# A change to a kernel

A Trainium2 kernel in raw Bass. Each change is traced through the code before it is run; then its result is given, and at the end why.

## The inputs

From the reference program:

~~~python
D_MODEL = 2048
BATCH = 1
SEQ = 512
DEPTH = 1
CHUNK = 64
D_CONV = 1024
CONV_WIDTH = 3
CONV_GROUPS = 16
D_SSM = 1024
SSM_GROUP = 16
N_SSM_GROUPS = D_SSM // SSM_GROUP
SSM_STATE = 64
DT_MIN = 1e-3
DT_MAX = 1e-1
N_EXPERTS = 16
N_EXPERT_GROUPS = 4
EXPERTS_PER_GROUP = N_EXPERTS // N_EXPERT_GROUPS
TOP_K = 2
D_FF = 1024
ROW_BLOCK = 128
LN_EPS = 1e-5
ALPHA = (2 * DEPTH) ** 0.25
BETA = (8 * DEPTH) ** -0.25
D_IN_PROJ = 3 * D_CONV + D_SSM + 2 * D_MODEL
kernel_name = "hybrid_conv_s5_moe_deepnorm"
~~~

The reference program's inputs, by name, type and shape:

~~~text
x: float32 [1, 512, 2048]
in_g: float32 [2048]
in_b: float32 [2048]
w_in: float32 [1, 2048, 8192]
conv_w: float32 [1, 3, 1024]
w_out_a: float32 [1, 1024, 2048]
ssm_a_re: float32 [1, 64, 64]
ssm_a_im: float32 [1, 64, 64]
ssm_log_dt: float32 [1, 64]
ssm_b_re: float32 [1, 64, 64, 16]
ssm_b_im: float32 [1, 64, 64, 16]
ssm_c_re: float32 [1, 64, 16, 64]
ssm_c_im: float32 [1, 64, 16, 64]
ssm_d: float32 [1, 1024]
w_glu: float32 [1, 1024, 4096]
w_o: float32 [1, 2048, 2048]
ln1_g: float32 [1, 2048]
ln1_b: float32 [1, 2048]
ln2_g: float32 [1, 2048]
ln2_b: float32 [1, 2048]
w_router: float32 [2048, 16]
b_router: float32 [16]
w_gate: float32 [1, 16, 2048, 1024]
w_up: float32 [1, 16, 2048, 1024]
w_down: float32 [1, 16, 1024, 2048]
~~~

## The kernel

This version passes the check below. Parts that the changes do not touch are left out, as marked.

~~~python
import math
import numpy as np
import concourse.bass as bass
from concourse import mybir
from contextlib import ExitStack
F32 = mybir.dt.float32
F32R = mybir.dt.float32r
I32 = mybir.dt.int32
BF16 = mybir.dt.bfloat16
ALU = mybir.AluOpType
ACT = mybir.ActivationFunctionType
AX = mybir.AxisListType
P = 128
T = 512
D = 2048
# ... lines 16 to 18 left out
G, H, N = 64, 16, 64
E, EG, EP = 16, 4, 4
F = 1024
EPS = 1e-5
ALPHA = 2.0 ** 0.25
TT = T // P
KD = D // P
# ... lines 26 to 29 left out
NCH = T // STEP
GG = G // 2
HG = GG // 2
N_U, N_CONV, N_OA, N_G, N_GLU, N_WO = 8, 24, 8, 32, 16, 16
# ... lines 34 to 38 left out
Q_WO = Q_GLU + N_GLU
Q_MOE = Q_WO + N_WO
PB = 24
NBLK = E + (2 * T - E) // P
# ... lines 43 to 45 left out
RM = 4
# ... lines 47 to 53 left out
class Link:
    def __init__(self, eng, sem):
        self.eng, self.sem, self.n = eng, sem, 0
    def go(self, ins):
        self.n += 1
        ins.then_inc(self.sem, 1)
    def wait(self):
        self.eng.wait_ge(self.sem, self.n)
    def link(self, ins):
        self.go(ins)
        self.wait()
# ... lines 65 to 68 left out
def tokens_by(pe, o, x_hi, x_lo, w_hi, w_lo, first, last):
    pe.matmul(o, lhsT=x_hi, rhs=w_hi, start=first, stop=False)
    pe.matmul(o, lhsT=x_lo, rhs=w_hi, start=False, stop=False)
    return pe.matmul(o, lhsT=x_hi, rhs=w_lo, start=False, stop=last)
def build_trunk(nc, x, in_g, in_b, w_in, conv_w, w_out_a, ssm_a_re, ssm_a_im, ssm_log_dt,
# ... lines 74 to 76 left out
    with ctx:
# ... lines 78 to 88 left out
        mx_hi = at("mx_hi", [P, KD, T], 64, F32R)
        mx_lo = at("mx_lo", [P, KD, T], 96, F32R)
# ... lines 91 to 109 left out
        W = at("W", [P, 2, HG, STEP + 1, H], 128)
# ... lines 111 to 129 left out
        x1 = at("x1", [P, TT, D], 128)
        lng1 = at("lng1", [P, D], 160)
        lnb1 = at("lnb1", [P, D], 168)
        x1T = at("x1T", [P, 2, KD, P], 176)
        lgT = at("lgT", [E, TT, P], 192)
        wr = at("wr", [P, KD, E], 196)
# ... lines 136 to 140 left out
        brb = at("brb", [P, E], 198)
        eio = at("eio", [P, 3, E], 198.125)
        gio = at("gio", [P, EG], 198.375)
        R = at("R", [P, 24, TT, E], 198.5)
# ... lines 145 to 147 left out
        xg_hi = at("xg_hi", [P, KD, P], 104, F32R)
        xg_lo = at("xg_lo", [P, KD, P], 112, F32R)
# ... lines 150 to 156 left out
        xr = at("xr", [P, TT, D], 0)
        lng2 = at("lng2", [P, D], 128)
        lnb2 = at("lnb2", [P, D], 136)
# ... lines 160 to 168 left out
        ident = small("ident", [P, P])
# ... lines 170 to 173 left out
        mv = small("mv", [P, TT, 2])
        rstd = small("rstd", [P, TT])
        nmr = small("nmr", [P, TT])
        tmp4 = small("tmp4", [P, TT])
        bst = small("bst", [P, TT, 4, 6])
        tab = small("tab", [P, 32], I32)
# ... lines 180 to 183 left out
        ahead = small("ahead", [P, 4])
        zeros = small("zeros", [P, NBLK + 1], I32)
        tokid = small("tokid", [P, TT], I32)
        assert base + place[0] * KB <= nc.sbuf_usable_end, (base + place[0] * KB, nc.sbuf_usable_end)
# ... lines 188 to 193 stand in the diff
        sg_d = nc.dram_tensor("sg_d", [2 * D, T], F32).ap()
        kp_d = nc.dram_tensor("kp_d", [GG, 2, H, 15 * H], F32).ap()
        y_d = nc.dram_tensor("y_d", [DS, STEP, NCH], F32).ap()
        x1_d = nc.dram_tensor("x1_d", [T, D], F32).ap()
        tok_d = nc.dram_tensor("tok_d", [(NBLK + 1) * P, 1], I32).ap()
        yb_d = nc.dram_tensor("yb_d", [NBLK * P, D], F32).ap()
        def sem(name):
            return ctx.enter_context(nc.semaphore(name))
# ... lines 202 to 205 left out
        s_used = sem("piece_used")
# ... lines 207 to 218 left out
        s_sq = sem("root_ready")
        s_rs = sem("row_scale_ready")
        s_xn = sem("rows_normalised")
        s_xm = sem("rows_scaled")
        s_rows = [sem(f"rows_ready{i}") for i in range(TT)]
# ... lines 224 to 238 left out
        s_bst = sem("ln1_statistics")
# ... lines 240 to 260 left out
        s_ysl = sem("ys_lo_ready")
        s_gin = sem("glu_inputs_loaded")
        s_sgt = sem("glu_gate_ready")
        s_gm = sem("mixed_ready")
# ... lines 265 to 270 stand in the diff
        s_x1c = sem("x1T_copied")
        s_log = sem("logits_done")
        s_lgt = sem("logits_copied")
        s_lgx = sem("logits_transposed")
        s_lgc = sem("logits_taken")
# ... lines 276 to 294 left out
        s_out = sem("output_stored")
# ... lines 296 to 300 left out
        def piece_rows(w, k0, nk, c0, nc_):
            return w[k0 * P:(k0 + nk) * P, bass.ds(c0, nc_)].rearrange("(k p) n -> p k n", p=P)
# ... lines 303 to 307 left out
        def _(sp):
            for t in range(TT):
                sp.dma_start(xin[:, t, :], x[0, t * P:(t + 1) * P, :]).then_inc(s_x[t], 16)
            def load(q, s, nk, src):
                sp.wait_ge(s_lo, q - RAW + 1)
                sp.dma_start(raw_v(s, nk), src).then_inc(s_raw[s], 16)
# ... lines 314 to 316 left out
            sp.dma_start(nat[:, 0, :], ssm_a_re[0].rearrange("(g r) n -> g (r n)", r=2)).then_inc(s_prm, 16)
            sp.dma_start(nat[:, 1, :], ssm_a_im[0].rearrange("(g r) n -> g (r n)", r=2)).then_inc(s_prm, 16)
            sp.dma_start(ldt[:], ssm_log_dt[0].rearrange("(g r) -> g r", r=2)).then_inc(s_ldt, 16)
            for c, b_ in enumerate((ssm_b_re, ssm_b_im)):
                sp.dma_start(braw[:, c, :, :], b_[0].rearrange("(g r) n h -> (r n) g h", r=2)).then_inc(s_prm, 16)
# ... lines 322 to 325 left out
            sp.dma_start(dnat[:], ssm_d[0].rearrange("(g q) -> g q", q=2 * H)).then_inc(s_prm, 16)
            sp.dma_start(cwn[:], conv_w[0].rearrange("w (a p) -> (w a) p", p=P)).then_inc(s_prm, 16)
            sp.wait_ge(s_const, 4)
            sp.dma_start(tok_d.rearrange("(p b) o -> p (b o)", p=P), zeros[:]).then_inc(s_zero, 16)
# ... lines 330 to 335 left out
            with sp.Fori(0, N_G // RAW) as r:
# ... lines 337 to 341 left out
            with sp.Fori(0, N_WO // RAW) as r:
                for i in range(RAW):
                    load(Q_WO + r * RAW + i, i, 4, piece_rows(w_o2, 4 * i, 4, r * 512, 512))
            def expert_piece(i, e):
# ... lines 346 to 351 left out
                if not isinstance(row, int):
                    row = sp.snap(row)
                return rows[bass.ds(row, 2 * P), c:c + 1024].rearrange("(k p) n -> p k n", p=P)
            def load_expert(q, i, e):
                s = i % RAWM
                if q is not None:
                    sp.wait_ge(s_lo, q - RAWM + 1)
                sp.dma_start(expert_raw(s).rearrange("p (k n) -> p k n", k=2), expert_piece(i % PB, e))\
                  .then_inc(s_rawm[s], 16)
            for i in range(RAW):
                load_expert(Q_MOE + i + RAWM - RAW, i, 0)
            sp.wait_ge(s_x1t, 4 * TT)
            sp.wait_ge(s_x1o, 16 * TT)
            for i in range(RAW, RAWM):
                load_expert(None, i, 0)
            def this_block(b, e):
                for i in range(RAWM, PB):
                    load_expert(Q_MOE + b * PB + i, i, e)
            def next_block(b, e):
                for i in range(PB, PB + RAWM):
                    load_expert(Q_MOE + b * PB + i, i, e)
            with sp.Fori(0, E - 1) as b:
                this_block(b, b)
                next_block(b, b + 1)
            sp.wait_ge(s_tab, 1)
            blocks = sp.value_load(tab[0:1, NBLK + 1:NBLK + 2], min_val=E, max_val=NBLK)
# ... lines 378 to 385 stand in the diff
                    sp.dma_start(xr[:, i, :], x1_d[i * P:(i + 1) * P, :]).then_inc(s_xr[i], 16)
# ... lines 387 to 392 stand in the diff
            lk.link(pool.memset(ident[:], 0.0))
            pool.affine_select(out=ident[:], in_=ident[:], compare_op=ALU.not_equal, fill=1.0, base=0,
                               pattern=[[-1, P]], channel_multiplier=1).then_inc(s_const, 1)
            pool.memset(zeros[:], 0).then_inc(s_const, 1)
            pool.memset(zrow[:], 0.0).then_inc(s_const, 1)
# ... lines 398 to 403 stand in the diff
                add_shift(xin, lnb, t, t + 1)
            pool.wait_ge(s_ldt, 16)
            pool.tensor_copy(nat[:, 2, :].rearrange("g (r n) -> g r n", r=2),
                             ldt[:].unsqueeze(2).to_broadcast([GG, 2, N])).then_inc(s_nat, 1)
            for t in range(TT):
                pool.wait_ge(s_rows[t], 1)
# ... lines 410 to 458 left out
            with pool.Fori(0, 8) as j:
                pool.wait_ge(s_gm, j + 2)
                for n, (src, row) in enumerate(((ya_d, j * UC), (sg_d, j * UC), (sg_d, j * UC + D))):
                    pool.dma_start(gin[:, n, :, :], src[bass.ds(row, UC), :]
                                   .rearrange("(c p) t -> p c t", p=P)).then_inc(s_gin, 16)
            pool.wait_ge(s_used, Q_WO)
            pool.wait_ge(s_x0o, 16 * TT)
            pool.dma_start(x1[:], x0_d.rearrange("(t p) d -> p t d", p=P)).then_inc(s_res, 16)
            pool.dma_start(lng1[:], ln1_g[0].partition_broadcast(P)).then_inc(s_lnp[1], 16)
            pool.dma_start(lnb1[:], ln1_b[0].partition_broadcast(P)).then_inc(s_lnp[1], 16)
            pool.dma_start(wr[:], w_router.rearrange("(k p) e -> p k e", p=P)).then_inc(s_lnp[1], 16)
            pool.dma_start(brb[:], b_router.partition_broadcast(P)).then_inc(s_lnp[1], 16)
            pool.wait_ge(s_gm, 10)
            pool.wait_ge(s_ml, 8)
            lk.link(pool.iota(RI[:, 0, 0:NOVER + 1], pattern=[[1, NOVER + 1]], base=0, channel_multiplier=0))
# ... lines 474 to 480 stand in the diff
                for k in range(2):
                    pool.indirect_dma_start(
                        out=tok_d[:, :], out_offset=bass.IndirectOffsetOnAxis(ap=dest[:, t, k:k + 1], axis=0),
# ... lines 484 to 486 left out
            def gather(b):
# ... lines 488 to 491 left out
                pool.indirect_dma_start(
                    out=xg[:], out_offset=None, in_=x1_d[:, :],
                    in_offset=bass.IndirectOffsetOnAxis(ap=bidx[:], axis=0)).then_inc(s_xg, 16)
# ... lines 495 to 498 left out
            blocks = pool.value_load(tab[0:1, NBLK + 1:NBLK + 2], min_val=E, max_val=NBLK)
            for b in range(E, NBLK):
                with pool.If(blocks > b):
                    gather(b + 1)
            pool.wait_ge(s_used, blocks * PB + Q_MOE)
            pool.wait_ge(s_x1o, blocks * 32 + 16 * TT)
# ... lines 505 to 507 left out
            for t in range(TT):
                for k in range(2):
                    pool.indirect_dma_start(
                        out=yg[:, t, k, :], out_offset=None, in_=yb_d[:, :],
# ... lines 512 to 520 stand in the diff
            act.dma_start(lnb[:], in_b.partition_broadcast(P)).then_inc(s_lnp[0], 16)
            def root(n):
                act.wait_ge(s_var, n + 1)
            def normalise(buf, t, n):
                act.wait_ge(s_rs, n)
                act.activation(buf[:, t, :], buf[:, t, :], ACT.Identity, bias=nmr[:, t:t + 1],
                               scale=rstd[:, t:t + 1]).then_inc(s_xn, 1)
            def rows_hi(t):
                for b in range(4):
                    act.wait_ge(s_tr, 4 * t + b + 1)
                    act.activation(xT_hi[:, 4 * b:4 * b + 4, t * P:(t + 1) * P],
                                   sets[t % 2][:, b, :].rearrange("p (k n) -> p k n", k=4), ACT.Copy)\
                       .then_inc(s_trh, 1)
                act.dma_start(x0_d[t * P:(t + 1) * P, :], xin[:, t, :]).then_inc(s_x0o, 16)
            def hi(q, s, whi_=whi, r=RD):
                act.wait_ge(s_raw[s], raw_count(q, s))
                if not isinstance(q, int) or q >= r:
                    act.wait_ge(s_used, q - r + 1)
                act.activation(whi_[:, s % r, :], raw[:, s, :], ACT.Copy).then_inc(s_hi, 1)
            def hi_expert(b, i):
                act.wait_ge(s_rawm[i % RAWM], b * (16 * PB // RAWM) + 16 * (i // RAWM + 1))
                act.wait_ge(s_used, b * PB + (Q_MOE + i - RM + 1))
                act.activation(mhi[:, i % RM, :], expert_raw(i % RAWM), ACT.Copy).then_inc(s_hi, 1)
# ... lines 544 to 546 left out
            act.activation(ahead[:, 2:3], ident[:, 0:1], ACT.Copy).then_inc(s_yb, 1)
            for t in range(TT):
                root(t)
                act.activation(tmp4[:, t:t + 1], rstd[:, t:t + 1], ACT.Sqrt).then_inc(s_sq, 1)
                normalise(xin, t, t + 1)
# ... lines 552 to 558 left out
            def leave(rows, view_out, view_in, func, buf, earlier, stored):
# ... lines 560 to 564 left out
                act.dma_start(rows, buf).then_inc(stored, 16)
            def after(m):
# ... lines 567 to 569 left out
                if m < Q_U:
                    i, part = divmod(n, 3)
                    if part == 0:
                        act.wait_ge(s_used, m + 1)
                        act.wait_ge(s_cm, i)
                        act.activation(cx[:], dn[:, 2 * (n % 2):2 * (n % 2) + 2, :], ACT.Copy).then_inc(s_cx, 1)
                    if part == 2:
# ... lines 577 to 579 left out
                        act.activation(pa_hi[:, 2 * i:2 * i + 2, :], ct[:], ACT.Copy).then_inc(s_pah, 1)
                elif m < Q_OA:
                    i = n - 12
                    act.wait_ge(s_used, m + 1)
# ... lines 584 to 588 left out
                elif m < Q_G:
                    j = m - Q_OA
                    act.wait_ge(s_used, m + 1)
# ... lines 592 to 594 left out
                else:
                    j = n - 24
                    act.wait_ge(s_used, m + 1)
# ... lines 598 to 600 left out
            def c_ready():
                act.wait_ge(s_ctr, 1)
                for c in range(2):
                    for a in range(2):
                        for r in range(2):
                            rows = slice(r * N, (r + 1) * N)
                            last = act.activation(
# ... lines 608 to 610 left out
                            last.then_inc(s_cc, 1)
            def v_ready(half, c):
# ... lines 613 to 616 left out
                for b in range(4):
                    act.activation(V[:, c, 4 * b:4 * b + 4, :], ex[:, b, :], ACT.Copy).then_inc(s_v, 1)
            def chunk_inputs(half):
                act.wait_ge(s_bu, half + 1)
                for c in range(2):
                    for b in range(2):
                        act.activation(S[:, c, 8 * b:8 * b + 8, :], ex[:, 2 * c + b, :], ACT.Copy).then_inc(s_s, 1)
# ... lines 624 to 630 left out
            for q in range(Q_GLU):
# ... lines 632 to 639 left out
                if q >= Q_G:
                    half, rel = divmod(q - Q_G, 16)
# ... lines 642 to 651 left out
            for k in range(8):
                act.activation(ys_hi[:, k, :].rearrange("p (n j) -> p j n", j=STEP),
                               yraw[:, k, :].rearrange("p (j n) -> p j n", j=STEP), ACT.Copy).then_inc(s_ysh, 1)
# ... lines 655 to 658 left out
            with act.Fori(0, 4) as r:
                for i in range(2):
# ... lines 661 to 664 left out
                    act.wait_ge(s_used, j * 2 + (Q_GLU + 2))
                    act.wait_ge(s_gm, j + 2)
                    act.activation(sgt[:], (dn, ex)[i][:, 2:4, :], ACT.Sigmoid).then_inc(s_sgt, 1)
                    act.wait_ge(s_gm, j + 3)
                    act.activation(mx_hi[:, bass.ds(2 * j, 2), :], gm[:], ACT.Copy).then_inc(s_mh, 1)
            with act.Fori(0, 3) as r:
                for i in range(4):
# ... lines 672 to 688 stand in the diff
                    act.wait_ge(s_x1t, 4 * t + n + 1)
# ... lines 690 to 699 stand in the diff
                act.wait_ge(s_xt, n * 2 + half + 1)
                for c in range(2):
                    k = 8 * half + 4 * c
                    act.activation(xg_hi[:, k:k + 4, :], banks[:, c, :].rearrange("p (k n) -> p k n", k=4),
                                   ACT.Copy).then_inc(s_xh, 1)
            def block_half_out(b, half):
                cols = slice(1024 * half, 1024 * (half + 1))
                act.activation(ybl[:, cols].rearrange("p (c n) -> p c n", c=2), ex[:, 2 * half:2 * half + 2, :],
                               ACT.Copy).then_inc(s_yb, 1)
                act.wait_ge(s_yb, b * 2 + 2 + half)
                act.dma_start(yb_d[bass.ds(b * P, P), cols], ybl[:, cols]).then_inc(s_x1o, 16)
            def this_block(b):
                for i in range(RM, PB):
                    hi_expert(b, i)
                    if i == 11:
                        act.wait_ge(s_used, b * PB + (Q_MOE + 8))
                        act.wait_ge(s_hm, b * 2 + 1)
                        for c in range(2):
                            act.activation(sil[:, c * 512:(c + 1) * 512], dn[:, c, :], ACT.Silu)\
                               .then_inc(s_sil, 1)
                    if i == 19:
                        for c in range(2):
                            act.wait_ge(s_ht, b * 2 + c + 1)
                            act.activation(h_hi[:, 4 * c:4 * c + 4, :],
                                           dn[:, 2 + c, :].rearrange("p (k n) -> p k n", k=4), ACT.Copy)\
# ... lines 725 to 728 left out
                act.wait_ge(s_used, b * PB + (Q_MOE + 20))
                act.wait_ge(s_x1o, b * 32 + 16 * TT)
                block_half_out(b, 0)
            def next_block(b):
                for i in range(PB, PB + RM):
                    hi_expert(b, i)
            def block_out(b):
                act.wait_ge(s_used, b * PB + (Q_MOE + 24))
                block_half_out(b, 1)
            block_rows_hi(0, 0)
            block_rows_hi(0, 1, ex)
            with act.Fori(0, E - 1) as b:
                this_block(b)
                next_block(b)
                block_out(b)
            act.wait_ge(s_tab, 1)
            blocks = act.value_load(tab[0:1, NBLK + 1:NBLK + 2], min_val=E, max_val=NBLK)
# ... lines 746 to 766 stand in the diff
            link = lk.link
            tt, ts, stt = dve.tensor_tensor, dve.tensor_scalar, dve.scalar_tensor_tensor
            def lo(q, s, whi_=whi, wlo_=wlo, r=RD):
                dve.wait_ge(s_hi, q + 1)
                tt(wlo_[:, s % r, :], raw[:, s, :], whi_[:, s % r, :].bitcast(F32), ALU.subtract).then_inc(s_lo, 1)
            def lo_expert(b, i):
                dve.wait_ge(s_hi, b * PB + (Q_MOE + i + 1))
                tt(mlo[:, i % RM, :], expert_raw(i % RAWM), mhi[:, i % RM, :].bitcast(F32), ALU.subtract)\
                    .then_inc(s_lo, 1)
            def stats(buf, t):
                for c in range(4):
                    lk.go(dve.bn_stats(bst[:, t, c, :], buf[:, t, c * 512:(c + 1) * 512]))
                lk.wait()
                link(dve.bn_aggr(mv[:, t, :], bst[:, t, :, :]))
            def row_scale(sl, n):
                ts(rstd[:, sl], mv[:, sl, 1], EPS, None, ALU.add).then_inc(s_var, 1)
                dve.wait_ge(s_sq, n)
                link(dve.reciprocal(nmr[:, sl], tmp4[:, sl]))
                link(tt(tmp4[:, sl], rstd[:, sl], nmr[:, sl], ALU.mult))
                link(tt(tmp4[:, sl], tmp4[:, sl], nmr[:, sl], ALU.mult))
                link(ts(tmp4[:, sl], tmp4[:, sl], -0.5, 1.5, ALU.mult, ALU.add))
                link(tt(rstd[:, sl], nmr[:, sl], tmp4[:, sl], ALU.mult))
                stt(nmr[:, sl], mv[:, sl, 0], -1.0, rstd[:, sl], ALU.mult, ALU.mult).then_inc(s_rs, 1)
            def scale_rows(buf, gain, t, n):
                dve.wait_ge(s_xn, n)
                tt(buf[:, t, :], buf[:, t, :], gain[:], ALU.mult).then_inc(s_xm, 1)
            def shift_rows(buf, shift, t, n):
                dve.wait_ge(s_xm, n)
                tt(buf[:, t, :], buf[:, t, :], shift[:], ALU.add).then_inc(s_rows[t], 1)
            def rows_lo(t):
                for b in range(4):
                    dve.wait_ge(s_trh, 4 * t + b + 1)
                    tt(xT_lo[:, 4 * b:4 * b + 4, t * P:(t + 1) * P],
                       sets[t % 2][:, b, :].rearrange("p (k n) -> p k n", k=4),
# ... lines 801 to 844 left out
            def parameters_1():
# ... lines 846 to 848 left out
                dve.tensor_copy(dgv[:], ex[0:2 * H, 0, 3 * GG:4 * GG]).then_inc(s_pcp, 1)
                dve.tensor_copy(cw[:], ex[:, 0, 4 * GG:4 * GG + 24].rearrange("p (w a) -> p a w", w=3)).then_inc(s_pcp, 1)
# ... lines 851 to 906 left out
            def times_a(dst, src, half, op, done=None):
# ... lines 908 to 912 left out
                lk.wait()
# ... lines 914 to 924 left out
            def w_steps(half, steps, done=None):
                for d in steps:
                    if d == 0:
# ... lines 928 to 930 left out
                        lk.wait()
                    else:
                        times_a(W[:, :, :, d, :], W[:, :, :, d - 1, :], half, ALU.subtract, done)
            def block_diagonal(half):
# ... lines 935 to 938 left out
                lk.wait()
# ... lines 940 to 942 left out
            def advance(half, power, dst, src, nb, done=None):
# ... lines 944 to 951 left out
                lk.wait()
# ... lines 953 to 966 left out
            def pad_k(half):
# ... lines 968 to 972 left out
                lk.wait()
                tt(kpd[:, :, 7, :], kpd[:, :, 7, :], dsk[:, half * HG:(half + 1) * HG, :], ALU.add)\
                    .then_inc(s_kp, 1)
            def conv_after(m):
# ... lines 977 to 979 left out
                if part == 1:
                    dve.wait_ge(s_cx, i + 1)
                    dve.wait_ge(s_used, m + 1)
                    tt(cv[:, :, 2:], b2, cx[:], ALU.mult).then_inc(s_cm, 1)
                    dve.wait_ge(s_cm, i + 1)
                    for k in range(CONV_WIDTH):
# ... lines 986 to 990 left out
                        lk.wait()
                if part == 2:
                    dve.wait_ge(s_used, m + 1)
# ... lines 994 to 998 left out
            for q in range(Q_GLU):
# ... lines 1000 to 1014 left out
                if q >= Q_G:
                    half, rel = divmod(q - Q_G, 16)
                    if rel == 1:
# ... lines 1018 to 1020 left out
                        else:
                            dve.wait_ge(s_used, Q_G)
# ... lines 1023 to 1058 left out
            with dve.Fori(0, 4) as r:
                for i in range(2):
# ... lines 1061 to 1067 left out
                    tt(gm[:], (dn, ex)[i][:, 0:2, :], sgt[:], ALU.mult).then_inc(s_link, 1)
# ... lines 1069 to 1074 left out
                    tt(mx_lo[:, bass.ds(2 * j, 2), :], gm[:], mx_hi[:, bass.ds(2 * j, 2), :].bitcast(F32),
# ... lines 1076 to 1078 left out
            def residual(c, banks):
                for t in range(TT):
                    stt(x1[:, t, bass.ds(c * 512, 512)], x1[:, t, bass.ds(c * 512, 512)], ALPHA,
                        banks[:, t, :], ALU.mult, ALU.add).then_inc(s_wof, 1)
                dve.wait_ge(s_wof, c * 4 + 4)
                for t in range(TT):
                    dve.bn_stats(bst[:, t, bass.ds(c, 1), :].rearrange("p o s -> p (o s)"),
                                 x1[:, t, bass.ds(c * 512, 512)]).then_inc(s_bst, 1)
            def wo_chunk(c, banks):
                dve.wait_ge(s_used, Q_WO + 4 * c + 4)
                residual(c, banks)
            dve.wait_ge(s_res, 16)
            for c in range(3):
                for i in range(4):
                    lo(Q_WO + 4 * c + i + 2, (i + 2) % RAW)
# ... lines 1094 to 1110 stand in the diff
                return R[:, i, :, :]
            def rg(i):
                return R[:, i, :, :].rearrange("p t (g e) -> p t g e", e=EP)
            def rs(i):
                return R[:, i, :, 0:EG]
            def over_e(ap):
                return ap.unsqueeze(3).to_broadcast([P, TT, EG, EP])
            def over_16(ap):
                return ap.unsqueeze(2).to_broadcast([P, TT, E])
# ... lines 1120 to 1126 stand in the diff
            link(tt(rv(0), rv(0), over_16(one), ALU.subtract))
            exp_of(rv(2), rv(0), rv(3), rv(4), rv(5), rv(6))
            link(dve.tensor_reduce(one, rv(2), AX.X, ALU.add))
            link(dve.reciprocal(one, one))
# ... lines 1131 to 1139 left out
            link(stt(rv(10), rv(8), -2.0, rv(2), ALU.mult, ALU.add))
# ... lines 1141 to 1147 left out
            lk.go(tt(rg(16), rg(8), over_e(rs(15)), ALU.mult))
            lk.go(tt(rg(17), rg(12), over_e(rs(15)), ALU.mult))
            lk.wait()
# ... lines 1151 to 1156 left out
            for k, i in enumerate((7, 11)):
                link(dve.tensor_reduce(R[:, 19, :, 0], rs(i), AX.X, ALU.add))
                link(tt(wts[:, :, k], R[:, 19, :, 0], one, ALU.mult))
            dve.wait_ge(s_rnk, 1)
            link(dve.tensor_copy(R[:, 20, :, :], dn[:, 3, 0:TT * E].rearrange("p (t e) -> p t e", t=TT)))
            cnt, ov, inc, kk = R[:, 21, 0, :], R[:, 21, 1, :], R[:, 21, 2, :], R[:, 21, 3, :]
            link(dve.tensor_copy(cnt, dn[:, 3, TT * E:(TT + 1) * E]))
            link(ts(ov, cnt, float(P), None, ALU.is_gt))
            for m in (2, 3):
                link(stt(ov, cnt, float(m * P), ov, ALU.is_gt, ALU.add))
            link(dve.tensor_tensor_scan(inc, ones[:], ov, 0.0, ALU.mult, ALU.add))
            link(tt(kk, inc, ov, ALU.subtract))
# ... lines 1169 to 1177 left out
            dve.tensor_copy(dest[:], R[:, 19, :, 0:2]).then_inc(s_dst, 1)
            link(tt(ovk[:], inc.unsqueeze(1).to_broadcast([P, NOVER + 1, E]),
                    ovn[:].unsqueeze(2).to_broadcast([P, NOVER + 1, E]), ALU.is_le))
            link(dve.tensor_reduce(R[:, 23, 0, 0:NOVER + 1], ovk[:], AX.X, ALU.add))
            link(ts(R[:, 23, 0, 0:NOVER + 1], R[:, 23, 0, 0:NOVER + 1], float(E - 1), None, ALU.min))
            lk.go(dve.tensor_copy(tab[:, 0:E], eio[:, 0, :]))
            lk.go(dve.tensor_copy(tab[:, E:NBLK + 1], R[:, 23, 0, 0:NOVER + 1]))
            lk.wait()
            ts(tab[:, NBLK + 1:NBLK + 2], inc[:, E - 1:E], float(E), None, ALU.add).then_inc(s_tab, 1)
            def block_rows_lo(n, half, banks=dn):
                for c in range(2):
                    dve.wait_ge(s_xh, n * 4 + 2 * half + c + 1)
                    k = 8 * half + 4 * c
                    tt(xg_lo[:, k:k + 4, :], banks[:, c, :].rearrange("p (k n) -> p k n", k=4),
                       xg_hi[:, k:k + 4, :].bitcast(F32), ALU.subtract).then_inc(s_xl, 1)
            def this_block(b):
                for i in range(RM, PB):
                    lo_expert(b, i)
                    if i == 18:
                        dve.wait_ge(s_used, b * PB + (Q_MOE + 16))
                        for c in range(2):
                            dve.wait_ge(s_sil, b * 2 + c + 1)
                            tt(hid[:, c * 512:(c + 1) * 512], sil[:, c * 512:(c + 1) * 512], dn[:, 2 + c, :],
                               ALU.mult).then_inc(s_hm, 1)
                    if i == 19:
                        for c in range(2):
                            dve.wait_ge(s_hh, b * 2 + c + 1)
                            tt(h_lo[:, 4 * c:4 * c + 4, :], dn[:, 2 + c, :].rearrange("p (k n) -> p k n", k=4),
# ... lines 1206 to 1209 left out
            def next_block(b):
                for i in range(PB, PB + RM):
                    lo_expert(b, i)
            block_rows_lo(0, 0)
            block_rows_lo(0, 1, ex)
            with dve.Fori(0, E - 1) as b:
                this_block(b)
                next_block(b)
            blocks = dve.value_load(tab[0:1, NBLK + 1:NBLK + 2], min_val=E, max_val=NBLK)
# ... lines 1219 to 1236 stand in the diff
            for t in range(TT):
                pe.wait_ge(s_rows[t], 1)
                for b in range(4):
                    if t >= 2:
                        pe.wait_ge(s_trl, 4 * (t - 2) + b + 1)
                    for k in range(4):
                        mm = pe.transpose(sets[t % 2][:, b, k * P:(k + 1) * P],
                                          xin[:, t, (4 * b + k) * P:(4 * b + k + 1) * P], ident[:])
                    mm.then_inc(s_tr, 1)
            def three(o, w, wl, r_, rl, first, last):
                pe.matmul(o, lhsT=w, rhs=r_, start=first, stop=False)
                pe.matmul(o, lhsT=w, rhs=rl, start=False, stop=False)
                return pe.matmul(o, lhsT=wl, rhs=r_, start=False, stop=last)
            def unit_piece(q, s, par, rhs, k0, first, last, banks=dn):
# ... lines 1251 to 1254 left out
                for k in range(8):
                    for c in range(2):
                        cs = slice(c * P, (c + 1) * P)
                        mm = three(banks[:, 2 * par + c, :], h[:, k, cs], l[:, k, cs],
                                   hi_[:, k0 + k, :], lo_[:, k0 + k, :], first and k == 0, last and k == 7)
                mm.then_inc(s_used, 1)
# ... lines 1261 to 1270 left out
            def parameter_transposes():
# ... lines 1272 to 1274 left out
                for i in range(3):
                    pe.transpose(ex[:, 0, i * GG:(i + 1) * GG], nat[:, i, :], ident[0:GG, 0:GG])
                pe.transpose(ex[0:2 * H, 0, 3 * GG:4 * GG], dnat[:], ident[0:GG, 0:GG])
                mm = pe.transpose(ex[:, 0, 4 * GG:4 * GG + 24], cwn[:], ident[0:24, 0:24])
                mm.then_inc(s_ptr, 1)
            def c_transposes():
                pe.wait_ge(s_pcp, 3)
                for c in range(2):
                    for a in range(8):
                        mm = pe.transpose(ex[:, 2 * c + a // 4, (a % 4) * P:(a % 4 + 1) * P],
                                          cnat[:, c, a, :, :].rearrange("p o n -> p (o n)"), ident[:])
                mm.then_inc(s_ctr, 1)
            def vt_transposes(half, c):
# ... lines 1288 to 1295 left out
                for g in range(HG):
                    mm = pe.transpose(ex[:, g // 4, (g % 4) * P:(g % 4 + 1) * P],
                                      VT[:, c, g, :, :].rearrange("p i h -> p (i h)"), ident[:])
                mm.then_inc(s_vtr, 1)
            def chunk_inputs(half):
                pe.wait_ge(s_u, 16 * 8 * (half + 1))
                pe.wait_ge(s_v, 8 * (half + 1))
                for c in range(2):
                    for g in range(HG):
                        for r in range(2):
                            slot = c * HG + g
                            mm = pe.matmul(ex[r * N:(r + 1) * N, slot // 8, (slot % 8) * NCH:(slot % 8 + 1) * NCH],
                                           lhsT=V[:, c, g, r * N:(r + 1) * N], rhs=U[:, 2 * g + r, :],
                                           start=True, stop=True)
                mm.then_inc(s_bu, 1)
            def kernels(half):
                pe.wait_ge(s_w, half + 1)
                pe.wait_ge(s_s, 4 * (half + 1))
                for g in range(HG):
                    for c in range(2):
                        mm = pe.matmul(ex[0:2 * H, g // 4, (g % 4) * P:(g % 4 + 1) * P],
# ... lines 1317 to 1319 left out
                mm.then_inc(s_k, 1)
            def outputs(half):
# ... lines 1322 to 1324 left out
                for g in range(HG):
                    for r in range(2):
# ... lines 1327 to 1329 left out
                        for c in range(2):
                            mm = pe.matmul(o[:, 1:], lhsT=W[rows, c, g, 1:, :].rearrange("p d h -> p (d h)"),
                                           rhs=S[rows, c, g, 0:NCH - 1], start=False, stop=(c == 1))
                mm.then_inc(s_y, 1)
            pe.wait_ge(s_trl, 16)
            for q in range(Q_GLU):
# ... lines 1336 to 1349 left out
                if q >= Q_G:
                    half, rel = divmod(q - Q_G, 16)
# ... lines 1352 to 1363 left out
            with pe.Fori(0, 4) as r:
                for i in range(2):
# ... lines 1366 to 1370 left out
                    unit_piece(q, (2 * i) % RAW, 0, (ys_hi, ys_lo), 0, True, True, (dn, ex)[i])
                    unit_piece(q + 1, (2 * i + 1) % RAW, 1, (ys_hi, ys_lo), 0, True, True, (dn, ex)[i])
            pe.wait_ge(s_ml, 7)
            for c in range(4):
                banks = (dn, ex)[c % 2]
                if c == 1:
                    pe.wait_ge(s_gm, 10)
                if c >= 2:
                    pe.wait_ge(s_wof, 4 * (c - 1))
                for i in range(4):
                    q = Q_WO + 4 * c + i
                    h = whi[:, q % RD, :].rearrange("p (k n) -> p k n", k=4)
                    l = wlo[:, q % RD, :].rearrange("p (k n) -> p k n", k=4)
# ... lines 1384 to 1409 stand in the diff
                            logits_transpose(t - 2)
                        if t >= 1:
                            router(t - 1)
# ... lines 1413 to 1419 stand in the diff
            router(TT - 1)
            logits_transpose(TT - 1)
            pe.wait_ge(s_const2, 2)
            pe.wait_ge(s_msk, 1)
            for t in range(TT + 1):
                o = dn[:, 3, t * E:(t + 1) * E]
                for t_ in range(t):
                    mm = pe.matmul(o, lhsT=onesb[:], rhs=mask[:, t_, :], start=(t_ == 0), stop=(t_ == t - 1 and t == TT))
                if t < TT:
                    mm = pe.matmul(o, lhsT=tri[:], rhs=mask[:, t, :], start=(t == 0), stop=True)
            mm.then_inc(s_rnk, 1)
            def rows_transpose(n, half, banks=dn):
                if half == 0:
                    pe.wait_ge(s_xg, n * 16 + 16)
                elif banks is dn:
                    pe.wait_ge(s_xl, n * 4 + 2)
                for k in range(8):
                    mm = pe.transpose(banks[:, k // 4, (k % 4) * P:(k % 4 + 1) * P],
                                      xg[:, (8 * half + k) * P:(8 * half + k + 1) * P], ident[:])
                mm.then_inc(s_xt, 1)
            def expert_matmuls(q, s, banks, xh, xl, k0, first, last):
                h = mhi[:, s % RM, :].rearrange("p (k n) -> p k n", k=2)
                l = mlo[:, s % RM, :].rearrange("p (k n) -> p k n", k=2)
                pe.wait_ge(s_lo, q + 1)
                for k in range(2):
                    for c in range(2):
                        cs = slice(c * 512, (c + 1) * 512)
                        mm = tokens_by(pe, banks[c], xh[:, k0 + k, :], xl[:, k0 + k, :], h[:, k, cs], l[:, k, cs],
                                       first and k == 0, last and k == 1)
                mm.then_inc(s_used, 1)
            def expert_piece(b, i):
                q = Q_MOE + b * PB + i
                i = i % PB
                if i < 16:
                    banks = [dn[:, 2 * (i // 8) + c, :] for c in range(2)]
                    expert_matmuls(q, i % RM, banks, xg_hi, xg_lo, 2 * (i % 8), i % 8 == 0, i % 8 == 7)
                else:
                    banks = [ex[:, 2 * ((i - 16) // 4) + c, :] for c in range(2)]
                    expert_matmuls(q, i % RM, banks, h_hi, h_lo, 2 * (i % 4), i % 4 == 0, i % 4 == 3)
            def this_block(b):
# ... lines 1460 to 1463 left out
                for c in range(2):
                    pe.wait_ge(s_hm, b * 2 + c + 2)
                    for k in range(4):
                        mm = pe.transpose(dn[:, 2 + c, k * P:(k + 1) * P],
                                          hid[:, (4 * c + k) * P:(4 * c + k + 1) * P], ident[:])
                    mm.then_inc(s_ht, 1)
# ... lines 1470 to 1476 left out
            def next_block(b):
                pe.wait_ge(s_xl, b * 4 + 8)
                for i in range(PB, PB + 3):
                    expert_piece(b, i)
            pe.wait_ge(s_dst, 1)
            rows_transpose(0, 0)
            rows_transpose(0, 1, ex)
# ... lines 1484 to 1487 left out
            with pe.Fori(0, E - 1) as b:
                this_block(b)
                next_block(b)
            pe.wait_ge(s_tab, 1)
            blocks = pe.value_load(tab[0:1, NBLK + 1:NBLK + 2], min_val=E, max_val=NBLK)
# ... lines 1493 to 1500 stand in the diff
def kernel(**inputs):
    import numpy as _np
    import concourse.bacc as _bacc
# ... lines 1504 to 1515 left out
~~~

## The check

Each version is built for the chip and then run in the instruction-level simulator with its race detector on. The run must end, and the outputs must be finite and agree with the reference within bounds. A version can fail by a data race, a semaphore race, a deadlock, NaN or inf, wrong values, a read of memory that it has not written, or a refusal by the build. The simulator fills memory that was never written with NaN and refuses most reads of bytes that still belong to an earlier tile.

## Change 1, to the kernel above

~~~diff
--- before.py
+++ after.py
@@ -188,6 +188,7 @@
         dn = ctx.enter_context(nc.psum_tensor("dn", [P, 4, 512], F32))
         ex = ctx.enter_context(nc.psum_tensor("ex", [P, 4, 512], F32))
         sets = (ex, dn)
+        sets1 = (dn, ex)
         x0_d = nc.dram_tensor("x0_d", [T, D], F32).ap()
         u_d = nc.dram_tensor("u_d", [DS, STEP, NCH], F32).ap()
         ya_d = nc.dram_tensor("ya_d", [D, T], F32).ap()
@@ -265,6 +266,7 @@
         s_mh = sem("mixed_hi")
         s_ml = sem("mixed_lo")
         s_wof = sem("w_o_banks_free")
+        s_wt = sem("w_o_tile_done")
         s_res = sem("residual_loaded")
         s_x1o = sem("x1_then_blocks_stored")
         s_x1t = sem("x1_transposed")
@@ -378,8 +380,8 @@
             with sp.Fori(E - 1, NBLK) as b:
                 with sp.If(b < blocks):
                     this_block(b, sp.value_load(tab[0:1, bass.ds(b, 1)], min_val=0, max_val=E - 1))
-                with sp.If(b < blocks - 1):
-                    next_block(b, sp.value_load(tab[0:1, bass.ds(b + 1, 1)], min_val=0, max_val=E - 1))
+                    with sp.If(b < blocks - 1):
+                        next_block(b, sp.value_load(tab[0:1, bass.ds(b + 1, 1)], min_val=0, max_val=E - 1))
             for i in range(TT + 2):
                 sp.wait_ge(s_lo, blocks * PB + (Q_MOE - RAWM + i + 1))
                 if i < TT:
@@ -387,6 +389,10 @@
                 else:
                     sp.dma_start((lng2, lnb2)[i - TT][:], (ln2_g, ln2_b)[i - TT][0].partition_broadcast(P))\
                       .then_inc(s_lnp[2], 16)
+            for t in range(TT):
+                sp.wait_ge(s_rows[t], 3)
+                sp.dma_start(out[0, t * P:(t + 1) * P, :], xr[:, t, :]).then_inc(s_out, 16)
+            sp.wait_ge(s_out, 16 * TT)
         @block.gpsimd
         def _(pool):
             lk = Link(pool, s_plink)
@@ -398,6 +404,10 @@
             pool.iota(tokid[:], pattern=[[P, TT]], base=0, channel_multiplier=1).then_inc(s_const, 1)
             def add_shift(buf, shift, t, n):
                 pool.wait_ge(s_xm, n)
+                pool.tensor_tensor(buf[:, t, :], buf[:, t, :], shift[:], ALU.add).then_inc(s_rows[t], 1)
+            def scale_shift(buf, gain, shift, t, n):
+                pool.wait_ge(s_xn, n)
+                lk.link(pool.tensor_tensor(buf[:, t, :], buf[:, t, :], gain[:], ALU.mult))
                 pool.tensor_tensor(buf[:, t, :], buf[:, t, :], shift[:], ALU.add).then_inc(s_rows[t], 1)
             pool.wait_ge(s_lnp[0], 32)
             for t in range(2):
@@ -474,7 +484,7 @@
             pool.tensor_copy(ovn[:], RI[:, 0, 0:NOVER + 1]).then_inc(s_const2, 1)
             pool.wait_ge(s_lnp[1], 64)
             for t in (1, 3):
-                add_shift(x1, lnb1, t, TT + t + 1)
+                scale_shift(x1, lng1, lnb1, t, TT + t + 1)
             pool.wait_ge(s_zero, 16)
             pool.wait_ge(s_dst, 1)
             for t in range(TT):
@@ -512,9 +522,7 @@
                         in_offset=bass.IndirectOffsetOnAxis(ap=back[:, t, k:k + 1], axis=0)).then_inc(s_yr[t], 16)
             pool.wait_ge(s_lnp[2], 32)
             for t in range(3):
-                pool.wait_ge(s_xn, 2 * TT + t + 1)
-                lk.link(pool.tensor_tensor(xr[:, t, :], xr[:, t, :], lng2[:], ALU.mult))
-                pool.tensor_tensor(xr[:, t, :], xr[:, t, :], lnb2[:], ALU.add).then_inc(s_rows[t], 1)
+                scale_shift(xr, lng2, lnb2, t, 2 * TT + t + 1)
         @block.scalar
         def _(act):
             act.dma_start(lng[:], in_g.partition_broadcast(P)).then_inc(s_lnp[0], 16)
@@ -672,17 +680,10 @@
                     hi(Q_WO + 4 * r + i + 2, (i + 2) % RAW)
             hi(Q_WO + 14, 2)
             hi(Q_WO + 15, 3)
-            act.wait_ge(s_used, Q_MOE)
-            for i in range(RM):
-                hi_expert(0, i)
-            root(TT)
-            act.activation(tmp4[:], rstd[:], ACT.Sqrt).then_inc(s_sq, 1)
-            for t in range(TT):
-                normalise(x1, t, TT + 1)
             def logits_out(t):
                 act.wait_ge(s_log, t + 1)
-                act.activation(lgT[:, t, :], sets[t % 2][0:E, 0, 0:P], ACT.Copy).then_inc(s_lgt, 1)
-            for t in range(TT):
+                act.activation(lgT[:, t, :], sets1[t % 2][0:E, 0, 0:P], ACT.Copy).then_inc(s_lgt, 1)
+            def x1_out(t):
                 act.wait_ge(s_rows[t], 2)
                 act.dma_start(x1_d[t * P:(t + 1) * P, :], x1[:, t, :]).then_inc(s_x1o, 16)
                 for n, b in enumerate((1, 2, 3, 0)):
@@ -690,10 +691,27 @@
                     if t >= 2 and n == 0:
                         act.wait_ge(s_log, t - 1)
                     act.activation(x1T[:, t % 2, 4 * b:4 * b + 4, :],
-                                   sets[t % 2][:, b, :].rearrange("p (k n) -> p k n", k=4), ACT.Copy)\
+                                   sets1[t % 2][:, b, :].rearrange("p (k n) -> p k n", k=4), ACT.Copy)\
                        .then_inc(s_x1c, 1)
                     if t >= 2 and n == 0:
                         logits_out(t - 2)
+            def ln1(t):
+                root(TT + t)
+                act.activation(tmp4[:, t:t + 1], rstd[:, t:t + 1], ACT.Sqrt).then_inc(s_sq, 1)
+                normalise(x1, t, TT + t + 1)
+            ln1(0)
+            ln1(1)
+            x1_out(0)
+            ln1(2)
+            ln1(3)
+            x1_out(1)
+            act.wait_ge(s_used, Q_MOE)
+            hi_expert(0, 0)
+            hi_expert(0, 1)
+            x1_out(2)
+            hi_expert(0, 2)
+            hi_expert(0, 3)
+            x1_out(3)
             logits_out(TT - 2)
             logits_out(TT - 1)
             def block_rows_hi(n, half, banks=dn):
@@ -746,21 +764,16 @@
             with act.Fori(E - 1, NBLK) as b:
                 with act.If(b < blocks):
                     this_block(b)
-                with act.If(b < blocks - 1):
-                    next_block(b)
-                with act.If(b < blocks):
+                    with act.If(b < blocks - 1):
+                        next_block(b)
                     block_out(b)
             for t in range(TT):
                 act.wait_ge(s_xr[t], 16)
                 act.activation(xr[:, t, :], xr[:, t, :], ACT.Copy, scale=ALPHA).then_inc(s_xa, 1)
             for t in range(TT):
-                root(TT + 1 + t)
+                root(2 * TT + t)
                 act.activation(tmp4[:, t:t + 1], rstd[:, t:t + 1], ACT.Sqrt).then_inc(s_sq, 1)
-                normalise(xr, t, TT + 2 + t)
-            for t in range(TT):
-                act.wait_ge(s_rows[t], 3)
-                act.dma_start(out[0, t * P:(t + 1) * P, :], xr[:, t, :]).then_inc(s_out, 16)
-            act.wait_ge(s_out, 16 * TT)
+                normalise(xr, t, 2 * TT + t + 1)
         @block.vector
         def _(dve):
             lk = Link(dve, s_link)
@@ -1094,17 +1107,27 @@
                 wo_chunk(c, (dn, ex)[c % 2])
             lo(Q_WO + 14, 2)
             lo(Q_WO + 15, 3)
-            wo_chunk(3, ex)
-            dve.wait_ge(s_bst, 16)
-            for t in range(TT):
-                lk.go(dve.bn_aggr(mv[:, t, :], bst[:, t, :, :]))
-            lk.wait()
-            row_scale(slice(0, TT), TT + 1)
+            def last_chunk(t):
+                if t < TT - 1:
+                    dve.wait_ge(s_wt, t + 1)
+                else:
+                    dve.wait_ge(s_used, Q_MOE)
+                stt(x1[:, t, 3 * 512:], x1[:, t, 3 * 512:], ALPHA, ex[:, t, :], ALU.mult, ALU.add).then_inc(s_wof, 1)
+                dve.wait_ge(s_wof, 12 + t + 1)
+                link(dve.bn_stats(bst[:, t, 3, :], x1[:, t, 3 * 512:]))
+                link(dve.bn_aggr(mv[:, t, :], bst[:, t, :, :]))
+                row_scale(slice(t, t + 1), TT + t + 1)
+            def finish(t, n):
+                scale_rows(x1, lng1, t, TT + t + 1)
+                shift_rows(x1, lnb1, t, n)
+            dve.wait_ge(s_bst, 12)
+            last_chunk(0)
+            last_chunk(1)
             dve.wait_ge(s_lnp[1], 64)
-            for t in range(TT):
-                scale_rows(x1, lng1, t, TT + t + 1)
-                if t % 2 == 0:
-                    shift_rows(x1, lnb1, t, TT + t + 1)
+            finish(0, TT + 1)
+            last_chunk(2)
+            last_chunk(3)
+            finish(2, TT + 2)
             for i in range(RM):
                 lo_expert(0, i)
             def rv(i):
@@ -1120,7 +1143,7 @@
             dve.wait_ge(s_const2, 2)
             for t in range(TT):
                 dve.wait_ge(s_lgx, t + 1)
-                tt(R[:, 0, t, :], sets[t % 2][:, 0, P:P + E], brb[:], ALU.add).then_inc(s_lgc, 1)
+                tt(R[:, 0, t, :], sets1[t % 2][:, 0, P:P + E], brb[:], ALU.add).then_inc(s_lgc, 1)
             dve.wait_ge(s_lgc, TT)
             one = R[:, 1, :, 0]
             link(dve.tensor_reduce(one, rv(0), AX.X, ALU.max))
@@ -1219,18 +1242,18 @@
             with dve.Fori(E - 1, NBLK) as b:
                 with dve.If(b < blocks):
                     this_block(b)
-                with dve.If(b < blocks - 1):
-                    next_block(b)
+                    with dve.If(b < blocks - 1):
+                        next_block(b)
             for t in range(TT):
                 dve.wait_ge(s_xa, t + 1)
                 dve.wait_ge(s_yr[t], 32)
                 link(stt(xr[:, t, :], yg[:, t, 0, :], wts[:, t, 0:1], xr[:, t, :], ALU.mult, ALU.add))
                 link(stt(xr[:, t, :], yg[:, t, 1, :], wts[:, t, 1:2], xr[:, t, :], ALU.mult, ALU.add))
                 stats(xr, t)
-                row_scale(slice(t, t + 1), TT + 2 + t)
+                row_scale(slice(t, t + 1), 2 * TT + t + 1)
             dve.wait_ge(s_lnp[2], 32)
             scale_rows(xr, lng2, TT - 1, 3 * TT)
-            shift_rows(xr, lnb2, TT - 1, 2 * TT + 1)
+            shift_rows(xr, lnb2, TT - 1, TT + 3)
         @block.tensor
         def _(pe):
             pe.wait_ge(s_const, 4)
@@ -1384,26 +1407,29 @@
                     pe.wait_ge(s_lo, q + 1)
                     if c == 0 and i == 3:
                         pe.wait_ge(s_ml, 8)
-                    for k in range(4):
-                        kk = 4 * i + k
-                        for t in range(TT):
-                            ts_ = slice(t * P, (t + 1) * P)
-                            mm = tokens_by(pe, banks[:, t, :], mx_hi[:, kk, ts_], mx_lo[:, kk, ts_],
-                                           h[:, k, :], l[:, k, :], kk == 0, kk == KD - 1)
+                    last = c == 3 and i == 3
+                    for n in range(4 * TT):
+                        (t, k) = divmod(n, 4) if last else divmod(n, TT)[::-1]
+                        kk, ts_ = 4 * i + k, slice(t * P, (t + 1) * P)
+                        mm = tokens_by(pe, banks[:, t, :], mx_hi[:, kk, ts_], mx_lo[:, kk, ts_],
+                                       h[:, k, :], l[:, k, :], kk == 0, kk == KD - 1)
+                        if last and k == 3 and t < TT - 1:
+                            mm.then_inc(s_wt, 1)
                     mm.then_inc(s_used, 1)
             def router(t):
                 pe.wait_ge(s_x1c, 4 * t + 4)
                 for k in range(KD):
-                    mm = pe.matmul(sets[t % 2][0:E, 0, 0:P], lhsT=wr[:, k, :], rhs=x1T[:, t % 2, k, :],
+                    mm = pe.matmul(sets1[t % 2][0:E, 0, 0:P], lhsT=wr[:, k, :], rhs=x1T[:, t % 2, k, :],
                                    start=(k == 0), stop=(k == KD - 1))
                 mm.then_inc(s_log, 1)
             def logits_transpose(t):
                 pe.wait_ge(s_lgt, t + 1)
-                pe.transpose(sets[t % 2][:, 0, P:P + E], lgT[:, t, :], ident[0:E, 0:E]).then_inc(s_lgx, 1)
-            pe.wait_ge(s_wof, 16)
+                pe.transpose(sets1[t % 2][:, 0, P:P + E], lgT[:, t, :], ident[0:E, 0:E]).then_inc(s_lgx, 1)
             pe.wait_ge(s_lnp[1], 64)
             for t in range(TT):
                 pe.wait_ge(s_rows[t], 2)
+                if t < 2:
+                    pe.wait_ge(s_wof, (12, 16)[t])
                 for b in (1, 2, 3, 0):
                     if b == 0:
                         if t >= 2:
@@ -1413,7 +1439,7 @@
                         if t >= 2:
                             pe.wait_ge(s_lgc, t - 1)
                     for k in range(4):
-                        mm = pe.transpose(sets[t % 2][:, b, k * P:(k + 1) * P],
+                        mm = pe.transpose(sets1[t % 2][:, b, k * P:(k + 1) * P],
                                           x1[:, t, (4 * b + k) * P:(4 * b + k + 1) * P], ident[:])
                     mm.then_inc(s_x1t, 1)
             logits_transpose(TT - 2)
@@ -1493,8 +1519,8 @@
             with pe.Fori(E - 1, NBLK) as b:
                 with pe.If(b < blocks):
                     this_block(b)
-                with pe.If(b < blocks - 1):
-                    next_block(b)
+                    with pe.If(b < blocks - 1):
+                        next_block(b)
 _INS = ["x", "in_g", "in_b", "w_in", "conv_w", "w_out_a", "ssm_a_re", "ssm_a_im", "ssm_log_dt",
         "ssm_b_re", "ssm_b_im", "ssm_c_re", "ssm_c_im", "ssm_d", "w_glu", "w_o",
         "ln1_g", "ln1_b", "ln2_g", "ln2_b", "w_router", "b_router", "w_gate", "w_up", "w_down"]
~~~

### Trace

1. The diff, hunk by hunk.
 - `sets1 = (dn, ex)` is a new name for the two PSUM tensors, and `s_wt` is a new semaphore.
 - SP: `next_block`'s `If` moves inside the `b < blocks` `If`. SP also takes the four output stores and the `s_out` wait.
 - Pool: `scale_shift` is added. It does gain and shift of x1 rows 1 and 3 after `s_xn`, and replaces the inline xr code.
 - ACT: LN1 is split per tile (`ln1(t)`), the x1 transposed copies become `x1_out(t)`, banks go through `sets1`, and the four `hi_expert(0, i)` calls are interleaved with `x1_out`.
 - ACT tail: `If` nesting, new root/normalise numbers, output stores removed.
 - DVE: `last_chunk(t)` and `finish(t, n)` replace `wo_chunk(3, ex)` and the batched LN1. Logits are read through `sets1`. The LN2 numbers change.
 - PE: the last W_o piece runs t-outer with `s_wt`. Router and transposes use `sets1`, and the `s_wof` 16 wait becomes (12, 16) per tile.
 - DVE and PE: the same `If` nesting.

2. `s_wt` and the last W_o piece. For `last`, `divmod(n, 4)` gives (t, k): n=0 is (0, 0), n=3 is (0, 3), n=15 is (3, 3). Otherwise the reversed pair gives t=n%4, k=n//4, the old order. `s_wt` rises at n=3, 7, 11, and n=15 carries `s_used`, so no matmul gets both. `last_chunk(0..2)` wait `s_wt` 1, 2, 3, and `last_chunk(3)` waits `s_used` Q_MOE. Could DVE read `ex` bank t while PE writes it? PE has moved to bank t+1 by then, and the Trainium skill's PSUM page makes the hazard one of bank and quadrant, so distinct banks are clean.

3. Counts of LN1. The input norm leaves `s_var`, `s_sq`, `s_rs` and `s_xn` at 4. For t=0, `row_scale(..., 5)` raises `s_var` to 5; `root(4)` waits 5; `s_sq` becomes 5; `s_rs` becomes 5; `normalise` waits `s_rs` 5 and brings `s_xn` to 5. For t=3 all are 8. LN2 starts with `root(8)`, waiting 9, and `row_scale` with 9; the last is 12, and `scale_rows(xr, ..., 12)` matches. `s_xm` is 4 after the input norm, then 5 and 6 from `finish(0)` and `finish(2)`, and 7 for xr row 3, equal to `TT + 3`. Pool's version does not touch `s_xm`. The counts agree.

4. Statistics. `wo_chunk` now runs for c=0..2, so `s_bst` ends at 12, which DVE waits. `bn_stats` of column 3 is linked before `bn_aggr`. `s_wof` is 12 before the tail, and `last_chunk(t)` waits 13+t after its own increment. Closed.

5. The operands of Pool's new `scale_shift` are x1, lng1 and lnb1, all SBUF. `s_lnp[1]` 64 covers the gains, `s_xn` covers the normalised row, and the link orders multiply before add. Legal for Pool, and rows 1 and 3 are disjoint from DVE's rows.

6. PSUM reuse in the transposes. Tile 0 goes to `dn`, whose last user is chunk 2, emptied at `s_wof` 12. Tile 1 goes to `ex`, emptied at 16. Each value is waited before its own tile's first transpose, so removing the blanket wait leaves nothing open here.

7. Early progress. ACT does `ln1(0)`, `ln1(1)`, then `x1_out(0)`. DVE does `last_chunk(0)`, `last_chunk(1)`, `finish(0)`, so `s_rows[0]` reaches 2 and PE transposes tile 0, giving `s_x1t` 1..4. DVE goes on to `last_chunk(2)`, which needs ACT's `ln1(2)`, placed after `x1_out(0)`; PE needs only `s_wof` 12 there, so no cycle forms. `ln1(3)` follows, then `x1_out(1)`: `s_rows[1]` comes from Pool and `s_wof` 16 from `last_chunk(3)`. At tile 1, b=0, PE runs `router(0)` after `s_x1c` 4, which `x1_out(0)` supplied. `s_x1t` reaches 8.

8. Does moving `hi_expert(0, 2)` and `hi_expert(0, 3)` behind `x1_out(2)` leave every waiter served? ACT's order is now `hi_expert(0, 0)`, `hi_expert(0, 1)`, `x1_out(2)`, `hi_expert(0, 2)`, `hi_expert(0, 3)`. In `x1_out(2)`, n runs over b = 1, 2, 3, 0 and each trip waits `s_x1t` 9, 10, 11, 12. At n=0 `logits_out(0)` is issued after `s_log` 1, so `s_lgt` reaches 1. The trip n=3 needs `s_x1t` 12.

9. `s_x1t` 12 is PE's tile 2, b=0. PE there runs `logits_transpose(0)` (`s_lgt` 1, satisfied, raising `s_lgx` to 1), `router(1)` (`s_x1c` 8, satisfied), then `pe.wait_ge(s_lgc, t - 1)`, that is `s_lgc` 1, before the four transposes that raise `s_x1t`.

10. `s_lgc` rises only in DVE's loop `tt(R[:, 0, t, :], sets1[t % 2][:, 0, P:P + E], brb[:], ALU.add).then_inc(s_lgc, 1)`. DVE's stream before it has `finish(2, ...)` and then `for i in range(RM): lo_expert(0, i)`, with RM = 4. `lo_expert(0, 2)` waits `s_hi` at `Q_MOE + 3`.

11. Who supplies `s_hi` = Q_MOE + 3? Pieces 0..Q_MOE-1 give Q_MOE (`lo` waits q+1), and `hi_expert(0, 0)` and `(0, 1)` give Q_MOE + 2. The third comes from `hi_expert(0, 2)`, which ACT issues after `x1_out(2)`. So ACT waits `s_x1t` 12 from PE; PE waits `s_lgc` 1 from DVE; DVE waits `s_hi` Q_MOE + 3 from ACT. Each wait sits in its engine's in-order stream, and none has another supplier. In the version before, all four `hi_expert` calls preceded the x1 copies, so DVE could pass `lo_expert`.

12. Could tile 2 escape the `s_lgc` wait? `t >= 2` and `b == 0` are Python conditions, true at t=2. DVE has no earlier read of logits. The cycle is unconditional.

13. Remaining places. The nested `If`s have the same truth values, since `b < blocks - 1` implies `b < blocks`, and all four engines nest alike. SP's stores wait `s_rows[t]` 3, which Pool and DVE supply. ACT's first write to x1T follows `s_x1t` 1, issued after PE's last W_o matmul, so moving it before `s_used` exposes no earlier PE read.

14. The earlier accesses traced are ordered, and the first certain failure is the three-engine cycle of steps 8 to 11. It does not depend on timing. The forecast is that the run stops in tile 2 with ACT, PE and DVE waiting on one another.

Verdict before the run: it deadlocks (chance of passing: 3 in 100).

### Result

The version deadlocked.

~~~text
DeadlockException: Deadlock detected!
simulate(): machine quiescent with 45 timeline(s) still parked — deadlock:
  core 0 I-1121: parked on SemWait { wait: SyncWait { sync_type: semaphore, id: 197, ant_name: Some("destinations_ready"), wait_mode: sem_ge_imm, wait_value: Some(1), wait_reg: None }, receive_overhead_ns: 8 }
  core 0 I-2168: parked on SemWait { wait: SyncWait { sync_type: semaphore, id: 189, ant_name: Some("x1_transposed"), wait_mode: sem_ge_imm, wait_value: Some(12), wait_reg: None }, receive_overhead_ns: 8 }
  core 0 I-373: parked on SemWait { wait: SyncWait { sync_type: semaphore, id: 189, ant_name: Some("x1_transposed"), wait_mode: sem_ge_imm, wait_value: Some(16), wait_reg: None }, receive_overhead_ns: 0 }
  core 0 I-4020: parked on SemWait { wait: SyncWait { sync_type: semaphore, id: 112, ant_name: Some("hi_written"), wait_mode: sem_ge_imm, wait_value: Some(107), wait_reg: None }, receive_overhead_ns: 7 }
  core 0 I-9835: parked on SemWait { wait: SyncWait { sync_type: semaphore, id: 194, ant_name: Some("logits_taken"), wait_mode: sem_ge_imm, wait_value: Some(1), wait_reg: None }, receive_overhead_ns: 29 }
[cut]
~~~

## Trying a fix

Steps 8 to 11 found it: `x1_transposed` 12 is ACT, `logits_taken` 1 is PE, `hi_written` 107 is DVE (Q_MOE is 104); `destinations_ready` 1 and `x1_transposed` 16 only follow. The repair takes tile 0's logits before `lo_expert(0, 2)`, keeping ACT's interleaving.

~~~diff
--- before.py
+++ after.py
@@ -1129,5 +1129,5 @@
             last_chunk(3)
             finish(2, TT + 2)
-            for i in range(RM):
+            for i in range(2):
                 lo_expert(0, i)
             def rv(i):
@@ -1145,4 +1145,7 @@
                 dve.wait_ge(s_lgx, t + 1)
                 tt(R[:, 0, t, :], sets1[t % 2][:, 0, P:P + E], brb[:], ALU.add).then_inc(s_lgc, 1)
+                if t == 0:
+                    for i in range(2, RM):
+                        lo_expert(0, i)
             dve.wait_ge(s_lgc, TT)
             one = R[:, 1, :, 0]
~~~

DVE now raises `s_lgc` to 1 needing only `s_hi` 106, so PE finishes tile 2, ACT leaves `x1_out(2)` and issues the last two `hi_expert` calls. DVE's remaining `lo_expert` calls then pass before the logits of tile 1, which PE needs only in tile 3. Piece order and `s_lo` counts stay the same. The remaining risk is a race in what comes after the stuck waits, which the deadlock hid. Chance of passing: 85 in 100.

The patched version passed the check.

The pass confirms that the cycle is gone and shows no second fault; the patched version was not run on a chip. The patch cures the fault and adds no wait. It gives up having all four `lo_expert(0, i)` calls before the logits reads. "needing only `s_hi` 106" is too narrow: that read also waits `s_const2` 2 and `s_lgx` 1. ACT, with `x1_out(2)` after `hi_expert(0, 3)`, was another place to mend.

## Why change 1 failed

The deciding rule comes from the code: each engine's stream blocks at its wait, and here every missing increment stands behind another blocked wait. The same semaphore waits would hang a chip; no chip run was made.

The trace in hindsight. The forecast was right, and steps 8 to 11 decided it. Step 12 rightly found the cycle unconditional, because the tile test is a Python condition. Step 3's starting counts of 4 rest partly on left-out lines for the input norm's `row_scale` calls. The result settles that tile 2 is reached, as step 7 traced. The trace named no second fault. The failing run stops before the nested `If` blocks and the moved output stores of step 13; the patched version leaves those lines alone and passed the check.

To carry over. When a change moves some of an engine's producing steps behind a wait on another engine, list each consumer of those steps and check whether its in-order stream also holds, later, an increment that the new wait needs, directly or through other engines.
